# A change to a kernel

A Trainium2 kernel in Tile. Each change is traced through the code before it is run; then its result is given, and at the end why.

## The inputs

From the reference program:

~~~python
D_MODEL = 1024
BATCH = 1
SEQ = 2048
DEPTH = 2
DEC_BATCH = 8
DEC_SEQ = 8
PAST_LEN = 4096
PAGE_SIZE = 128
N_A = DEPTH // 2
N_B = DEPTH - N_A
D_RNN = D_MODEL
N_RNN_BLOCKS = 8
RNN_BLOCK = D_RNN // N_RNN_BLOCKS
CONV_W = 4
RGLRU_C = 8.0
N_HEADS = 16
HEAD_DIM = D_MODEL // N_HEADS
D_ATTN = N_HEADS * HEAD_DIM
Q_BLOCK = 128
EPS = 1e-6
kernel_name = "hawk_fox_yoco_step"
_drawn_inputs = setup_inputs
def setup_inputs(seed: int = 0) -> dict:
    key = jax.random.key(seed)
    ks = list(jax.random.split(key, 32))
    f32 = jnp.float32
    n_pages = PAST_LEN // PAGE_SIZE
    n_used = DEC_BATCH * n_pages
    n_pool = n_used + n_used // 4
    nrm = lambda k, s, sc: jax.random.normal(k, s, f32) * sc
    x_prompt = nrm(ks[0], (BATCH, SEQ, D_MODEL), 1.0)
    x_sample = nrm(ks[1], (DEC_BATCH, DEC_SEQ, D_MODEL), 1.0)
    b_f = jax.random.uniform(ks[2], (N_HEADS,), f32, 1.0, 6.0)
    cache_k = nrm(ks[3], (n_pool, PAGE_SIZE, N_HEADS, HEAD_DIM), 1.0)
    cache_v = nrm(ks[4], (n_pool, PAGE_SIZE, N_HEADS, HEAD_DIM), 1.0)
    cache_logf = jax.nn.log_sigmoid(nrm(ks[5], (n_pool, PAGE_SIZE, N_HEADS), 1.0) + b_f)
    state_rnn = nrm(ks[6], (N_A, DEC_BATCH, D_RNN), 0.5)
    state_conv = nrm(ks[7], (N_A, DEC_BATCH, CONV_W - 1, D_RNN), 1.0)
    page_table = jax.random.permutation(ks[8], n_pool)[:n_used].reshape(DEC_BATCH, n_pages).astype(jnp.int32)
    p_lam = jax.random.uniform(ks[9], (N_A, D_RNN), f32, 0.9, 0.999)
    return {
        "x_prompt": x_prompt,
        "x_sample": x_sample,
        "cache_k": cache_k,
        "cache_v": cache_v,
        "cache_logf": cache_logf,
        "state_rnn": state_rnn,
        "state_conv": state_conv,
        "page_table": page_table,
        "a_pre_norm": 1.0 + nrm(ks[10], (N_A, D_MODEL), 0.05),
        "a_post_norm": 1.0 + nrm(ks[11], (N_A, D_MODEL), 0.05),
        "a_w_in": nrm(ks[12], (N_A, D_MODEL, 2 * D_RNN), D_MODEL ** -0.5),
        "a_conv_w": nrm(ks[13], (N_A, CONV_W, D_RNN), CONV_W ** -0.5),
        "a_conv_b": nrm(ks[14], (N_A, D_RNN), 0.02),
        "a_w_ga": nrm(ks[15], (N_A, N_RNN_BLOCKS, RNN_BLOCK, RNN_BLOCK), RNN_BLOCK ** -0.5),
        "a_b_ga": nrm(ks[16], (N_A, D_RNN), 0.1),
        "a_w_gx": nrm(ks[17], (N_A, N_RNN_BLOCKS, RNN_BLOCK, RNN_BLOCK), RNN_BLOCK ** -0.5),
        "a_b_gx": nrm(ks[18], (N_A, D_RNN), 0.1),
        "a_lambda": jnp.log(p_lam) - jnp.log1p(-p_lam),
        "a_w_out": nrm(ks[19], (N_A, D_RNN, D_MODEL), D_RNN ** -0.5),
        "kv_norm": 1.0 + nrm(ks[20], (D_MODEL,), 0.05),
        "w_kv": nrm(ks[21], (D_MODEL, 2 * D_ATTN + N_HEADS), D_MODEL ** -0.5),
        "b_f": b_f,
        "b_pre_norm": 1.0 + nrm(ks[22], (N_B, D_MODEL), 0.05),
        "b_post_norm": 1.0 + nrm(ks[23], (N_B, D_MODEL), 0.05),
        "b_w_in": nrm(ks[24], (N_B, D_MODEL, 2 * D_ATTN), D_MODEL ** -0.5),
        "b_w_out": nrm(ks[25], (N_B, D_ATTN, D_MODEL), D_ATTN ** -0.5),
    }
def setup_inputs(seed=0):
    import zlib
    import numpy as np
    out = dict(_drawn_inputs(seed))
    spreads = {}
    factors = {}
    for name, (base, spread) in spreads.items():
        noise = np.random.default_rng([zlib.crc32(name.encode()), seed]).standard_normal(out[name].shape)
        drawn = base * np.exp(spread * noise) if base else spread * noise
        out[name] = __import__('jax').numpy.asarray(drawn.astype(out[name].dtype))
    for name, factor in factors.items():
        out[name] = (out[name] * factor).astype(out[name].dtype)
    return out
~~~

## The kernel

This version passes the check below. Parts that the changes do not touch are left out, as marked.

~~~python
from contextlib import ExitStack
from functools import partial
from itertools import islice
import concourse.bass as bass
import concourse.tile as tile
from concourse import mybir
from concourse.bass import ds
from concourse.masks import make_identity
from concourse._compat import with_exitstack
F32 = mybir.dt.float32
F32R = mybir.dt.float32r
I32 = mybir.dt.int32
# ... lines 13 to 17 left out
P = 128
D = 1024
KB = 8
SEQ = 2048
DB = 8
DS = 8
NSAMP = DB * DS
H = 16
HD = 64
# ... lines 27 to 29 left out
WC = 256 + H
EPS = 1e-6
RSQRT_MAGIC = 1597463007.0
CHUNKS_A = (1024, 1024)
A0_BUFS = 4
CHUNKS_B = (1024, 512, 512)
B_ORDER = [("k", 0)] + [("q", c) for c in range(4)] + [("k", 1), ("v", 0), ("v", 1), ("k", 2), ("k", 3), ("v", 2), ("v", 3)]
B_ORDER += [("g", c) for c in range(4)]
B_ENDS = B_ORDER[:9] + B_ORDER[12:] + B_ORDER[9:12]
SHARE = 1.13
SPAN = 0.9
LEAD = 18
RAMP = 8
NS = 3
SHARE0 = 2.0
LEFT = 16
# ... lines 46 to 52 stand in the diff
AFT = 14
class Turns:
    def __init__(self, nc, pattern):
        table = {"V": nc.vector, "G": nc.gpsimd, "A": nc.scalar}
        self.engines = [table[c] for c in pattern]
        self.i = 0
    def __call__(self):
        e = self.engines[self.i % len(self.engines)]
        self.i += 1
        return e
SYNC = mybir.DependencyInfo(mybir.DependencyClass.Sync, mybir.DependencyReason.DATA)
ORDER = mybir.DependencyInfo(mybir.DependencyClass.NoSync, mybir.DependencyReason.DATA)
def f(ap):
    return ap.bitcast(F32)
@with_exitstack
def tile_hawk_fox(
    ctx: ExitStack,
# ... lines 70 to 74 left out
):
    nc = tc.nc
    V, A, G, T, S = nc.vector, nc.scalar, nc.gpsimd, nc.tensor, nc.sync
    def cp(eng, out, in_):
        if eng is A:
            A.copy(out, in_)
        elif eng is G:
            G.tensor_scalar(out, in_, 1.0, 0.0, op0=ALU.mult, op1=ALU.add)
        else:
            V.tensor_copy(out, in_)
    def tt(eng, out, a, b, op):
        eng.tensor_tensor(out, a, b, op=op)
# ... lines 87 to 90 left out
    def paged():
        return tc.issue_after(place["S"]) if "S" in place else ExitStack()
    def together(mms, after=(), beside=False):
        first = mms[0]().ins
        for d in after:
            tc.add_manual_dep(first, d.ins.name, SYNC)
        if beside:
            behind("T", first)
        with tc.high_priority(), tc.issue_after(first):
            for mm in mms[1:]:
                mm()
# ... lines 102 to 111 left out
    class SC:
        def __init__(self, i, t0, n, width):
# ... lines 114 to 120 left out
            self.groups = [(lo, hi - lo) for lo, hi in zip(edges, edges[1:])]
            self.mh = max(w for _, w in self.groups)
# ... lines 123 to 131 left out
    for s in sca:
        s.oh, s.ol = ({c0: dt_(f"o{x}{s.i}_{c0}", [D, C]) for c0, C in s.groups} for x in "hl")
    xh_d, xl_d = (dt_(f"x{x}d", [CHUNKS_B[2] // P, P, KB, P]) for x in "hl")
    og_d = [dt_(f"ogd{qc}", [D, 512]) for qc in range(SEQ // 512)]
    x1s_d = dt_("x1s", [NSAMP, D])
    x1_d = dt_("x1", [SEQ, D])
    kd_d, qd_d = dt_("kd", [D, 2, SEQ]), dt_("qd", [D, 2, SEQ])
    sg_d = dt_("sgd", [D, SEQ])
    v_d = dt_("vd", [SEQ, D])
    nc_d = dt_("ncd", [H, 3, SEQ])
    ks_d, vs_d = dt_("ksd", [NSAMP, D]), dt_("vsd", [NSAMP, D])
    qs_d = dt_("qsd", [DB, 32, 4, KB, DS])
    pd_d = [dt_(f"pd{i}", [4, 32, 4, 512]) for i in range(2)]
    c_d = dt_("cd", [2, 4, 4, DB, NPG // 4, 256])
    cn_d = dt_("cnd", [H, NSAMP])
# ... lines 147 to 153 left out
    gv = ct("gv", [P, KB, 43])
    hb_ga, hb_gx = ct("hb_ga", [P, KB]), ct("hb_gx", [P, KB])
    nsp4, psp4 = ct("nsp4", [P, KB]), ct("psp4", [P, KB])
    bfB = ct("bfB", [P, H])
    halo = ct("halo", [P, KB, 3])
    G.memset(halo[:, :, :], 0.0)
    hcar = ct("hcar", [P, KB])
    G.memset(hcar[:, :], 0.0)
    ccar = ct("ccar", [H, 1])
    G.memset(ccar[:, :], 0.0)
    st_s = ct("st_s", [P, KB, 32])
    st_p = ct("st_p", [P, KB, 4])
    sgs = ct("sgs", [P, KB, NSAMP])
    oTs = ct("oTs", [P, KB, NSAMP])
# ... lines 168 to 170 left out
    def sbuf(es, name, side=None):
        return es.enter_context(tc.tile_pool(name=name, bufs=1, side=side, reuse_waits="tile"))
    def banks(es, name, n):
        return es.enter_context(tc.tile_pool(name=name, bufs=n, space=PSUM, reuse_waits="tile"))
    psum = {}
    def mmp(name="mm"):
        return psum["mm"].tile([P, 512], F32, name=name, tag="mm", bufs=4)
    def tpp(name="tp"):
        return psum["mm"].tile([P, 512], F32, name=name, tag="tp", bufs=2)
    small = ctx.enter_context(tc.tile_pool(name="small", bufs=4))
    def rsqrt(ss, m, scale, post=None, w=1):
        mt, y, t = (small.tile([P, 4], F32, name=f"nr_{c}", tag=f"nr_{c}")[:m, :w] for c in "myt")
        V.tensor_scalar(mt, ss, scale, EPS, op0=ALU.mult, op1=ALU.add)
        V.tensor_scalar(y.bitcast(I32), mt.bitcast(I32), -0.5, RSQRT_MAGIC, op0=ALU.mult, op1=ALU.add)
        for it in range(3):
            if w == 1:
                V.scalar_tensor_tensor(t, y, mt, y, op0=ALU.mult, op1=ALU.mult)
            else:
                tt(V, t, y, y, ALU.mult)
                tt(V, t, t, mt, ALU.mult)
            V.tensor_scalar(t, t, -0.5, 1.5, op0=ALU.mult, op1=ALU.add)
            if it == 2 and post is not None:
                V.scalar_tensor_tensor(y, y, post, t, op0=ALU.mult, op1=ALU.mult)
            else:
                tt(V, y, y, t, ALU.mult)
        return y
    def log1p_into(pool, out, e, shape):
# ... lines 198 to 201 left out
        tt(V, s_[:], s_[:], e, ALU.mult)
        tt(V, z_[:], s_[:], s_[:], ALU.mult)
        V.tensor_scalar(out, z_[:], 1.0 / 17, 1.0 / 15, op0=ALU.mult, op1=ALU.add)
        for c in (13, 11, 9, 7, 5, 3):
            tt(V, out, out, z_[:], ALU.mult)
            V.tensor_scalar(out, out, 1.0, 1.0 / c, op0=ALU.mult, op1=ALU.add)
        tt(V, out, out, z_[:], ALU.mult)
        V.scalar_tensor_tensor(out, out, 1.0, s_[:], op0=ALU.add, op1=ALU.mult)
        V.tensor_scalar(out, out, 2.0, 0.0, op0=ALU.mult, op1=ALU.add)
    lin = ExitStack()
    psum["dec"] = banks(ctx, "psd", 2)
    psum["mm"] = banks(lin, "mm0", 6)
    def prologue():
        with tc.tile_pool(name="pro", bufs=1, side="right") as pro:
            rows = pro.tile([43, D], F32, name="rows")
            S.dma_start(rows[0:1, :], a_pre_norm)
            S.dma_start(rows[1:5, :], a_conv_w[0])
            S.dma_start(rows[5:6, :], a_conv_b)
            S.dma_start(rows[6:7, :], a_b_ga)
            S.dma_start(rows[7:8, :], a_b_gx)
            S.dma_start(rows[8:9, :], a_lambda)
            S.dma_start(rows[9:10, :], kv_norm.rearrange("(o d) -> o d", o=1))
            S.dma_start(rows[10:11, :], b_pre_norm)
            S.dma_start(rows[11:35, :], state_conv[0].rearrange("b j d -> (b j) d"))
            S.dma_start(rows[35:43, :], state_rnn[0])
            tp = mmp()
            for k in range(KB):
                T.transpose(tp[:, k * 43:(k + 1) * 43], rows[:, k * P:(k + 1) * P], ident[:43, :43])
            V.tensor_copy(gv[:, :, :].rearrange("p k c -> p (k c)"), tp[:, :KB * 43])
            V.tensor_scalar(hb_ga[:, :], gv[:, :, 6], 0.5, 0.0, op0=ALU.mult, op1=ALU.add)
            V.tensor_scalar(hb_gx[:, :], gv[:, :, 7], 0.5, 0.0, op0=ALU.mult, op1=ALU.add)
            S.dma_start(bfB[:, :], b_f.rearrange("(o h) -> o h", o=1).broadcast_to([P, H]))
    def decays():
        lam = gv[:, :, 8]
        e = small.tile([P, KB], F32, name="sp_e", tag="sp_e")
        sp = small.tile([P, KB], F32, name="sp_l", tag="sp_l")
        V.scalar_tensor_tensor(e[:, :], lam, -1.0, lam, op0=ALU.mult, op1=ALU.max)
        A.activation(e[:, :], e[:, :], AF.Exp, scale=-1.0)
        log1p_into(small, sp[:], e[:], [P, KB])
        V.tensor_scalar(e[:, :], lam, -1.0, 0.0, op0=ALU.mult, op1=ALU.max)
        tt(V, sp[:, :], sp[:, :], e[:, :], ALU.add)
        V.tensor_scalar(nsp4[:, :], sp[:, :], -4.0, 0.0, op0=ALU.mult, op1=ALU.add)
        V.tensor_scalar(psp4[:, :], sp[:, :], 4.0, 0.0, op0=ALU.mult, op1=ALU.add)
    def cache_sums(pro):
# ... lines 246 to 251 left out
        for b4 in range(2):
            idx = pro.tile([P, 1], I32, name="idx", tag="idx", bufs=1)
            S.dma_start(idx[:, :], page_table[b4 * 4:(b4 + 1) * 4].rearrange("b (p o) -> (b p) o", o=1))
            lg = pro.tile([P, P, H], F32, name="lg", tag="lg", bufs=1)
# ... lines 256 to 260 left out
            yield
            tot = pro.tile([P, H], F32, name="tot", tag="tot", bufs=1)
# ... lines 263 to 281 left out
    class Later:
        def __init__(self):
            self.t, self.q = 0, []
        def after(self, d, fn):
            self.q.append((self.t + d, fn))
# ... lines 287 to 295 left out
    later = Later()
    def evac_pair(ph, pl, ps, engh=None, engl=None):
# ... lines 298 to 314 left out
    class Weights:
        def __init__(self, parts, g=None):
# ... lines 317 to 326 left out
        def split(self):
# ... lines 328 to 348 left out
    class Feed:
# ... lines 350 to 357 left out
        def split(self):
# ... lines 359 to 363 left out
    class Out:
# ... lines 365 to 376 left out
        def split(self, n):
# ... lines 378 to 388 left out
        def product(self, ps, m, j, oh, ol):
            mm3(ps[:m, :], lambda k: oh[:, k, :m], lambda k: ol[:, k, :m],
                lambda k: self.t[j * 4 + k // 2][0][:, k % 2, :], lambda k: self.t[j * 4 + k // 2][1][:, k % 2, :], KB)
# ... lines 392 to 395 left out
    def sumsq(pool, srcs, m):
        parts = small.tile([P, 2], F32, name="sq2", tag="sq2")
# ... lines 398 to 410 left out
    class Norm0:
# ... lines 412 to 425 left out
        def norm(self, n):
            todo = list(range(self.n, min(self.n + n, len(self.s.tiles))))
# ... lines 428 to 430 left out
            parts = small.tile([P, 2, 4], F32, name="sq8", tag="sq8")
# ... lines 432 to 447 left out
        def turned(self, xs, todo):
            while todo:
# ... lines 450 to 455 left out
                todo = self.norm(2)
                yield done
    def phase_a1(s, xs, a0, covered, feed, wk, out, then, begin):
# ... lines 459 to 504 left out
        def scan(n, c0, C, a, w, ti, tg):
# ... lines 506 to 519 left out
            oh = wk.tile([P, mh], F32R, name="oh", tag="oh", bufs=2)
            ol = wk.tile([P, mh], F32R, name="ol", tag="ol", bufs=2)
# ... lines 522 to 600 left out
    def states(s, pool):
        for st, cnt, done in ((st_s, 32, s.i == 0), (st_p, 4, s is sca[-1])):
            if not done:
                continue
            for j in range(2):
                so = pool.tile([32, 512], F32, name="so", tag="so")
                sl = slice(j * 512, (j + 1) * 512)
# ... lines 608 to 617 left out
    def phase_a2(s, out, pool, put):
        lds, yps = {}, {}
        def load(i):
# ... lines 621 to 623 left out
            oh = pool.tile([P, KB, P], F32R, name="ohT", tag="ohT", bufs=2)
            ol = pool.tile([P, KB, P], F32R, name="olT", tag="olT", bufs=2)
# ... lines 626 to 632 left out
        def product(i, j):
            col, m, samp, tok = s.tiles[i]
            ps = mmp("y")
            out.product(ps, m, j, lds[i][0], lds[i][1])
            yps[i, j] = ps
        def post(i):
# ... lines 639 to 641 left out
            x1 = pool.tile([P, D], F32, name="x1", tag="x1", bufs=2)
            ss = sumsq(pool, y, m)
            r = rsqrt(ss[:m], m, 0.25 / D, post=0.5)
            for j in range(2):
                sl = slice(j * 512, (j + 1) * 512)
# ... lines 647 to 652 left out
        def finish(i):
            col, m, samp, tok = s.tiles[i]
            xt = lds[i][2]
            dst = put(s.g0 + col)
            if len(dst) == 3:
                turn(xt, m, *dst)
            else:
                th = pool.tile([P, KB, P], F32R, name="thT", tag="thT")
                tl = pool.tile([P, KB, P], F32R, name="tlT", tag="tlT")
                turn(xt, m, th, tl, 0)
                for t, d in ((th, xh_d), (tl, xl_d)):
                    S.dma_start(d[dst[0] // P], f(t[:, :, :m]))
# ... lines 665 to 720 left out
    def phase_b(s, x, feed, nk, early, order):
# ... lines 722 to 725 left out
        with ExitStack() as es:
# ... lines 727 to 743 left out
            def token_major(kind, cc):
# ... lines 745 to 749 left out
                for i, (col, m, samp, tok) in enumerate(s.tiles):
# ... lines 751 to 759 left out
                    sl = slice(cc * 256, (cc + 1) * 256)
                    dst = (ks_flat if samp else kp_flat[tok:tok + m]) if isk else (vs_flat if samp else vp_flat[tok:tok + m])
# ... lines 762 to 831 left out
        G.affine_select(lb3, lb3, pattern=[[-DS, DB], [0, DS]], compare_op=ALU.is_ge, fill=0.0, base=0,
                        channel_multiplier=1)
        G.affine_select(lb3, lb3, pattern=[[DS, DB], [1, DS]], compare_op=ALU.is_ge, fill=0.0, base=0,
                        channel_multiplier=-1)
        ps = mmp("cn")
# ... lines 837 to 841 left out
        for _ in gen:
# ... lines 843 to 864 left out
    def decode(es, turns, nraw, nktr, ahead):
# ... lines 866 to 890 left out
        last, qbs = [], {}
        def bank(name, tag="d"):
            return psum["dec"].tile([P, 512], F32, name=name, tag=tag, bufs=1)
# ... lines 894 to 935 left out
        def keys(t, xs):
# ... lines 937 to 944 left out
            def scores(g, pp, kt):
                sp = bank("dS", "d" if ahead or pp == 0 else "o")
                def score(h, x, a):
                    blk = (h * 2 + x) * 32
                    return T.matmul(sp[a * 32:(a + 1) * 32, h * P:(h + 1) * P], qw[:, pp * 2 + h // 2, h % 2 * 2 + x, :],
                                    kt[:, :, a, blk:blk + 32], start=(x == 0), stop=(x == 1))
                together([partial(score, h, x, a) for h in range(4) for x in range(2) for a in range(4)], beside=True)
                sv = t.sc[:, g * 4:(g + 1) * 4, pp * 4:(pp + 1) * 4, :].rearrange("p n h i -> p h n i")
                tt(V, sv, sp[:, :].rearrange("p (h n i) -> p h n i", h=4, n=4), sv, ALU.subtract)
                V.tensor_reduce(gmx[:, g, pp * 4:(pp + 1) * 4], sv, axis=AX.XY, op=ALU.max)
            def new_scores(raw):
# ... lines 956 to 958 left out
                def score(h, x):
                    blk = (h * 2 + x) * 32
                    return T.matmul(sp[:32, h * DS:(h + 1) * DS], qw[:, h // 2, h % 2 * 2 + x, :], kx[:, blk:blk + DS],
                                    start=(x == 0), stop=(x == 1))
                together([partial(score, h, x) for h in range(8) for x in range(2)])
                tt(V, t.cn[:, :, :], sp[:DS, :64].rearrange("p (h j) -> p h j", h=8), t.cn[:, :, :], ALU.subtract)
                tt(V, t.cn[:, :, :], t.cn[:, :, :], maskN[:, :].unsqueeze(1).to_broadcast([DS, 8, DS]), ALU.add)
                V.tensor_reduce(gmx[:DS, 2, :], t.cn[:, :, :], axis=AX.X, op=ALU.max)
            for x in xs:
                g, n = divmod(x, 4)
                if n == 0:
                    t.kts = [pool.tile([P, 4, 4, 256], F32, name="ktr", tag="ktr", bufs=nktr) for _ in range(2)]
                raw, _ = pages(cache_k, b, hg, x)
# ... lines 972 to 974 left out
                for pp in range(2):
                    behind("V", V.transpose(t.kts[pp][:, n], raw[:, :, pp * 256:(pp + 1) * 256]).ins)
                    if n == 3:
                        dl.after(1 + pp, lambda g=g, pp=pp, kt=t.kts[pp]: scores(g, pp, kt))
# ... lines 979 to 981 left out
                    yield QK
        def softmax(t):
# ... lines 984 to 987 left out
            while dl.q:
                dl.tick()
                yield HOP
            V.tensor_reduce(mx[:, :8], gmx[:, :, :].rearrange("p g h -> p h g"), axis=AX.X, op=ALU.max)
            mp = bank("dm")
            T.transpose(mp[:, :P], mx[:, :], ident[:, :])
# ... lines 994 to 996 left out
            T.matmul(mp[:, P:P + 8], mr[:, :, :].rearrange("h a q -> h (a q)"), ident[:, :8], start=True, stop=True)
# ... lines 998 to 1001 left out
            yield 3 * HOP
            ss = pool.tile([P, 2, 8], F32, name="dss", tag="dss")
            tt(V, t.cn[:, :, :], t.cn[:, :, :], nm[:DS, :].unsqueeze(2).to_broadcast([DS, 8, DS]), ALU.add)
            A.activation(pn[:DS, :, :DS], t.cn[:, :, :], AF.Exp)
            V.tensor_reduce(ss[:DS, 1, :], pn[:DS, :, :DS], axis=AX.X, op=ALU.add)
            for j in range(4):
                for h in (2 * j, 2 * j + 1):
                    A.activation(t.sc[:, :, h, :], t.sc[:, :, h, :], AF.Exp, bias=nm[:, h:h + 1], accum_out=ss[:, 0, h:h + 1])
                if t.next:
                    place_q(*t.next, j)
                yield HOP
            tt(V, ss[:DS, 0, :], ss[:DS, 0, :], ss[:DS, 1, :], ALU.add)
            dg = pool.tile([P, 8, DS], F32, name="ddg", tag="ddg")
            tt(V, dg[:, :, :], ss[:, 0, :].unsqueeze(2).to_broadcast([P, 8, DS]),
               qmask[:, :].unsqueeze(1).to_broadcast([P, 8, DS]), ALU.mult)
            sp = bank("dsum")
            T.matmul(sp[:, :64], ones[:, :], dg[:, :, :].rearrange("p h q -> p (h q)"), start=True, stop=True)
# ... lines 1019 to 1023 left out
            if ahead:
                for _ in range(4):
                    yield 0
            sx = pool.tile([P, 4, 8, 8, DS], F32, name="sx", tag="sx")
            pd = pd_d[t.odd]
            with paged() if ahead else ExitStack():
# ... lines 1030 to 1035 left out
            A.copy(pc[:32, :].rearrange("p (h q) -> p h q", h=8), pt[:, :, :DS])
            t.sx = sx
        def values(t, xs):
# ... lines 1039 to 1043 left out
            def products(i, raw, came):
                def mm(d, a):
                    c = ((i + d) % 2 * 2 + a) * 32
                    return T.matmul(op[c:c + 32, :256], sx[:, d, i // 4, a * 4:(a + 1) * 4, :].rearrange("p h q -> p (h q)"),
                                    raw[:, d, a * 256:(a + 1) * 256],
                                    start=(i + d < 2), stop=(i + d == NPG - 1))
                together([partial(mm, d, a) for d in range(4) for a in range(2)], came, True)
            def new_products(raw):
                for a in range(2):
                    T.matmul(op[a * 32:(a + 1) * 32, :256], pc[:, a * 32:(a + 1) * 32], raw[:, a * 256:(a + 1) * 256],
                             start=False, stop=True)
            for x in xs:
                raw, came = t.raws.pop(0) if t.raws else pages(cache_v, b, hg, x)
                dl.after(2 if ahead and x == 0 else 1, lambda i=x * 4, raw=raw, came=came: products(i, raw, came))
                if x == 5:
                    t.rown = new_rows(vs_d, b, hg)
                yield 2 * PV
                dl.tick()
                yield 2 * PV
            if xs[-1] < 7:
                return
            dl.after(1, lambda: new_products(t.rown))
            dl.flush()
            ob = pool.tile([P, 256], F32, name="ob", tag="ob")
            A.copy(ob[:, :], op[:, :256])
            yield PV
            sp = bank("dres")
            for pr in range(4):
                T.matmul(sp[:, pr * 16:(pr + 1) * 16], ob[:, pr % 2 * P:(pr % 2 + 1) * P], sel[:, pr * 16:(pr + 1) * 16],
                         start=True, stop=True)
            for h2 in range(2):
# ... lines 1075 to 1077 left out
                tt(V, oTs[hp, hg * 4:(hg + 1) * 4, b * DS:(b + 1) * DS], pv_[:, :, h2, :], rv[:, :, h2, :], ALU.mult)
        def period(p, t, n):
# ... lines 1080 to 1082 left out
            for who, x in (("v", 5), ("k", 0), ("v", 6), ("k", 1), ("v", 7), ("k", 2), ("k", 3), ("v", 0), ("k", 4),
                           ("v", 1), ("k", 5), ("v", 2), ("k", 6), ("v", 3), ("k", 7), ("v", 4)):
                if (who, x) == ("v", 0):
                    yield from chain_
                if who == "k" and n:
                    yield from keys(n, [x])
                elif who == "v" and (t if x < 5 else p):
                    yield from values(t if x < 5 else p, [x])
                if x > 4 or who == "k" and x < 4:
                    yield from islice(chain_, 2)
        fetch_q(turns[0][0])
        for pr in range(4):
            place_q(*turns[0], pr)
        ts = [Turn(it) for it in range(len(turns))]
        begin(ts[0])
        yield from keys(ts[0], range(8))
        if ahead:
            for p, t, n in zip([None] + ts, ts, ts[1:] + [None]):
                yield from period(p, t, n)
            yield from values(ts[-1], [5, 6, 7])
        else:
            for t, n in zip(ts, ts[1:] + [None]):
                yield from softmax(t)
                yield from values(t, range(8))
                if n:
                    begin(n)
                    yield from keys(n, range(8))
    def attention(es):
        pool = sbuf(es, "att")
        ps3 = psum["att"]
        ops2 = ps3.tile([P, 512], F32, name="ops", tag="ops", bufs=1)
        ps3.tile([P, 512], F32, name="st", tag="st", bufs=2)
        pool.tile([P, 512], F32, name="acc", tag="acc", bufs=NACC)
        pool.tile([P, 512], F32, name="p", tag="p", bufs=NP)
        pool.tile([P, 512], F32, name="oT", tag="oT", bufs=5)
        pool.tile([P, 512], F32, name="sgt", tag="sgt", bufs=2)
        vvs = [pool.tile([P, 8, HD], F32, name=f"vvt{i}") for i in range(3)]
        kas = [pool.tile([P, SEQ // 2], F32R, name=f"ka{i}") for i in range(3)]
        kbs = [pool.tile([P, SEQ], F32R, name="kbt0")]
        qbs = [pool.tile([P, 512], F32R, name=f"qbt{i}") for i in range(NQ)]
        maskb = pool.tile([P, 512], F32, name="maskb")
        kbs.append(pool.tile([P, SEQ], F32R, name="kbt1"))
        for i in range(NQ):
            if i % 3 == 0 and i < 6:
                kb = kbs[i // 3]
                G.memset(f(kb[64:P, :]), 0.0)
                G.memset(f(kb[96:100, :]), 1.0)
# ... lines 1130 to 1134 left out
                G.affine_select(maskb[:, :], maskb[:, :], pattern=[[-1, 512]], compare_op=ALU.is_ge, fill=NEG, base=384,
                                channel_multiplier=1)
        identB, causal = (pool.tile([P, P], mybir.dt.bfloat16, name=n) for n in ("identB", "causal"))
        V.tensor_copy(identB[:, :], ident[:, :])
        G.memset(causal[:, :], 0.0)
        G.affine_select(causal[:, :], causal[:, :], pattern=[[1, P]], compare_op=ALU.is_ge, fill=NEG, base=0,
                        channel_multiplier=-1)
        sel = pool.tile([P, 4, P], F32R, name="sel16")
        rr = pool.tile([P, 512], F32R, name="r16")
        mrows = [pool.tile([P, P], F32, name=f"mrow{i}") for i in range(2)]
        for t in (f(sel[:, :, :]), f(rr[:, :]), mrows[0][:, :], mrows[1][:, :]):
            G.memset(t, 0.0)
        for h2 in range(2):
            tt(V, sel[:16, :, h2 * HD:(h2 + 1) * HD], ident[:16, h2 * 4:h2 * 4 + 4].unsqueeze(2).to_broadcast([16, 4, HD]),
# ... lines 1149 to 1156 stand in the diff
        def halves(h):
            return ((0, half), (half, SEQ)) if h == 0 else ((0, SEQ),)
        queue = [A]
        def load_keys(h):
            kb = kbs[h % 2]
            loaded.add(h)
# ... lines 1163 to 1175 stand in the diff
            queue[0].dma_start(f(qbs[u % NQ][0:64, :]), qd_d[h * HD:(h + 1) * HD, 0, qc * 512:(qc + 1) * 512])
        def load_low(u):
            if u < len(units):
                h, qc = units[u]
                qa = qas[u] = pool.tile([P, 512], F32R, name="qa", tag="qa", bufs=4)
                queue[0].dma_start(f(qa[:, :]), qd_d[h * HD:(h + 1) * HD, :, qc * 512:(qc + 1) * 512].rearrange("d x t -> (d x) t"))
        def top(u, j, ck):
            h, qc = units[u]
            assert h in loaded and u < done[1]
            kb, qb = kbs[h % 2], qbs[u % NQ]
            if (j, ck) == (0, 0):
                mxs[u] = small.tile([P, 4, 4], F32, name="mxs", tag="mxs")
            mx = mxs[u]
            w = 512 if ck < qc else (j + 1) * P
            ps = ps3.tile([P, 512], F32, name="sx", tag="sx", bufs=3)
            T.matmul(ps[:, :w], qb[0:96, j * P:(j + 1) * P], kb[0:96, ck * 512:ck * 512 + w], start=True, stop=True)
            if ck < qc:
# ... lines 1193 to 1196 left out
            if j == 3 and ck == qc:
                later.after(1, lambda: tops(u))
        def tops(u):
            h, qc = units[u]
            m = mrows[u % 2]
            V.tensor_reduce(m[:, :4], mxs.pop(u)[:, :, :qc + 1], axis=AX.X, op=ALU.max)
            def row():
                ps = ps3.tile([P, 512], F32, name="mps", tag="sx", bufs=3)
                T.transpose(ps[:, :P], m[:, :], ident[:, :])
                for j in range(4):
                    A.mul(qbs[u % NQ][96:100, j * P:(j + 1) * P], ps[:4, :P], less[:, j:j + 1])
            later.after(1, row)
        accs, a_l = [], Turns(nc, ADD)
        def finish(u, ops, acc):
            h, qc = units[u]
            pr, h2 = divmod(h, 2)
            if u % 8 == 0:
                oTs_["sums"] = pool.tile([P, 32], F32, name="sums", tag="sums", bufs=2)
            sums = oTs_["sums"]
            if h2 == 0:
                oTs_[qc] = pool.tile([P, 512], F32, name="oT", tag="oT", bufs=5)
            oT = oTs_[qc][h2 * HD:(h2 + 1) * HD, :].rearrange("d (a r c) -> d a r c", a=2, r=2)
            for r in range(2):
                A.copy(oT[:, :, r, :], ops[r * HD:(r + 1) * HD, :].rearrange("d (a c) -> d a c", a=2))
            accs.append((qc, acc))
            if len(accs) == 4 or h == H - 1:
                later.after(2, lambda todo=accs[:]: total(h2, sums, todo, h >= H - 2))
                accs.clear()
            if u >= len(units) - 4:
                later.after(5, lambda oT=[oTs_[qc]]: norm(pr, sums, qc, 1, oT))
            elif u % 8 == 7:
                later.after(5, lambda oT=[oTs_[c] for c in range(4)]: norm(pr, sums, 0, 4, oT))
        def total(h2, sums, todo, single):
            ps = ps3.tile([P, 512], F32, name="tot", tag="sx", bufs=3)
            for qc, acc in todo:
                T.matmul(ps[qc * 32:(qc + 1) * 32, :], ones[:, :32], acc[:, :], start=True, stop=True)
            cs = pool.tile([P, 512], F32, name="cs", tag="p", bufs=NP)
            rows = slice(0, P) if len(todo) == 4 else slice(qc * 32, (qc + 1) * 32)
            A.copy(cs[rows, :], ps[rows, :])
            if single:
                for qc, acc in todo:
                    j = qc * 2 + h2
                    S.dma_start(sums[j * 16:(j + 1) * 16, :], cs[qc * 32:qc * 32 + 1, :].rearrange("o (r c) -> o r c", r=16))
            else:
                S.dma_start(sums[h2 * HD:(h2 + 1) * HD, :], cs[:, :].rearrange("(q z) (r c) -> z q r c", z=32, r=16)[0])
        def norm(pr, sums, q0, n, oT):
# ... lines 1243 to 1246 left out
            tt(V, rs[1][ps_, :], sums[ps_, :], f(rs[0][ps_, :]), ALU.subtract)
# ... lines 1248 to 1250 left out
            def gate(qc, sg):
                ps = ps3.tile([P, 512], F32, name="rp", tag="sx", bufs=3)
                T.matmul(ps[:, :], sel[:, qc, :], rr[:, :], start=True, stop=True)
                tt(G, sg[:, :], sg[:, :], oT[qc - q0][:, :], ALU.mult)
                tt(V, sg[:, :], sg[:, :], ps[:, :], ALU.mult)
                def store():
                    with paged():
                        S.dma_start(og_d[qc][pr * P:(pr + 1) * P, :], sg[:, :])
                if n == 4:
                    later.after(AFT, store)
                else:
                    store()
            def fetch(qc):
                sg = pool.tile([P, 512], F32, name="sgt", tag="sgt", bufs=2)
                with paged():
                    S.dma_start(sg[:, :], sg_d[pr * P:(pr + 1) * P, qc * 512:(qc + 1) * 512])
                later.after(3, lambda: gate(qc, sg))
            for qc in range(q0, q0 + n):
                later.after((3 + 2 * (qc % 2) + (AFT + 7) * (qc // 2) if n == 4 else 2 * (qc - q0)), lambda qc=qc: fetch(qc))
        tasks = [(u, j, ck) for u, (h, qc) in enumerate(units) for j in range(4) for ck in range(qc + 1)]
        nks = [(qc + 1) * 4 for _, qc in units]
        start = [sum(nks[:u]) for u in range(len(units))]
        done = [0, 0, 0]
        def advance(tick):
            need = 0
            for u in range(len(units)):
                need = max(need, start[u] + nks[u] - 2 * max(0, start[u] - min(LEAD, RAMP + tick) - tick))
                if start[u] > tick + 40:
                    break
            while done[0] < min(need, len(tasks)):
                u, j, ck = tasks[done[0]]
                while done[1] <= min(u + 1, len(units) - 1):
                    load_unit(done[1])
                    done[1] += 1
                top(u, j, ck)
                done[0] += 1
# ... lines 1287 to 1302 stand in the diff
                wide[0] += 1
# ... lines 1304 to 1311 stand in the diff
                if tick < (start[v - 2] if v < 4 else min(max(start[v - 2], start[v - 3] + AFT), start[v] - 3)):
                    break
                with paged():
# ... lines 1315 to 1326 stand in the diff
                kx = slice(k % 8 * P, (k % 8 + 1) * P)
                ps = scores_bank()
                place["T"] = T.matmul(ps[:, lo:], ka[:, kx], qa[:, lo:], start=True, stop=False).ins
                T.matmul(ps[:, lo:], kb[:, ks], qb[:, lo:], start=False, stop=(k < qc * 4))
# ... lines 1331 to 1360 stand in the diff
                later.tick()
                if k + sum(nks[u - u % 4:u]) == 0 and h + 1 < H:
                    load_keys(h + 1)
                yield 4.1 * (512 - lo) * 0.42 + (done[0] - before) * 213
    lent, dec_done = {}, []
    rows = [(NSAMP, None, x1s_d[:, :], ys_flat)]
    rows += [(P, t, x1_d[t:t + P], yp_flat[t:t + P]) for t in range(SEQ - P, -1, -P)]
    proj = {}
    def project_ready(es):
        pool = sbuf(es, "projw", "right")
        proj["g"] = pool.tile([P, D], F32, name="bpostB")
        S.dma_start(proj["g"][:, :], b_post_norm.broadcast_to([P, D]))
        out = proj["out"] = Out(b_w_out[0], 0).place(pool)
        with ExitStack() as st:
# ... lines 1375 to 1377 left out
            for i in range(8):
                yield 2000
                out.split(i + 1)
    def project(es):
        bpostB, out = proj["g"], proj["out"]
        def tiled(t):
            return t.rearrange("p (k t) -> p k t", k=KB)
        def gated_rows(i, og):
            m, t, res, _ = rows[i]
            if t is None:
                tt(V, og[:, :, :m], oTs[:, :, :], sgs[:, :, :], ALU.mult)
            else:
                S.dma_start(og[:, :, :], og_d[t // 512][:, t % 512:t % 512 + P].rearrange("(k p) t -> p k t", p=P))
        def residual(i, x1):
            m, t, res, _ = rows[i]
            S.dma_start(x1[:m, :], res)
        def split(i, og, oh, ol):
            m = rows[i][0]
            cp(A, oh[:, :, :m], og[:, :, :m])
            tt(V, ol[:, :, :m], og[:, :, :m], f(oh[:, :, :m]), ALU.subtract)
        def post(i, pool, yps, x1, y):
            m, t, res, dst = rows[i]
            ss = sumsq(pool, yps, m)
# ... lines 1401 to 1419 stand in the diff
                fn(i, *(sets[i % 2][n] for n in names))
        for i in range(2):
            part(i, gated_rows, "og")
            part(i, residual, "x1")
        part(0, split, "og", "oh", "ol")
        for i in range(len(rows)):
            b = sets[i % 2]
            yps = []
            for j in range(2):
                ps = b["ps"](j)
                out.product(ps, rows[i][0], j, b["oh"], b["ol"])
                yps.append(ps)
                if j == 0:
                    part(i + 2, gated_rows, "og")
                    part(i + 1, split, "og", "oh", "ol")
            post(i, pool, yps, b["x1"], b["y"])
            part(i + 2, residual, "x1")
            if i == 3:
                later.flush()
    a_in = [[(0, a_w_in[0, :, n * P:(n + 1) * P]), (P, a_w_in[0, :, D + n * P:D + (n + 1) * P])] for n in range(KB)]
    b_cols = {"k": (w_kv, 0, 9), "v": (w_kv, D, 9), "q": (b_w_in[0], 0, 10), "g": (b_w_in[0], D, 10)}
    def b_in(order):
        todo = [([(0, src[:, c0 + c * 256:c0 + (c + 1) * 256])], g) for kind, c in order for src, c0, g in [b_cols[kind]]]
        todo[0][0].append((256, w_kv[:, 2 * D:]))
        return todo
    def recur(s, a0, xs, covered, ex, out, then, begin, ready=None):
        with ExitStack() as ek:
            wk = sbuf(ek, f"a1_{s.i}")
            xs.extend(alloc_groups(sbuf(ex, f"xa_{s.i}"), s, len(xs), len(s.groups)))
            feed = Feed([(a_in[n],) for n in range(KB)])
# ... lines 1450 to 1456 left out
            phase_a1(s, xs, a0, covered, feed, wk, out, turnover, begin)
    def shared(parts, nk, early=False):
        with ExitStack() as es:
            i = parts[0][0].i
            wpool["st"], wpool["ns"] = sbuf(es, f"wb_{i}"), 1 if i == 0 else NS
            feed = Feed([w for *_, order in parts for w in b_in(order)])
            feed.fetch()
            feed.fetch()
            for s, x, order in parts:
                yield from phase_b(s, x(), feed, nk, early, order)
    def steps(gen, n):
        for _ in range(n):
            next(gen)
    es0, es1, xe0, te0, wo = (ExitStack() for _ in range(5))
    a00 = Norm0(sca[0], sbuf(es0, "a0_0", "right"))
    todo = a00.norm(2)
    out = Out(a_w_out[0], 4)
    x0, a2 = [], []
    def turn0():
        es0.close()
        a2.append(phase_a2(sca[0], out, sbuf(te0, "a2_0", "right"), lambda g: (*x0, g)))
        out.place(sbuf(wo, "wo_0", "right"))
    xs = []
    recur(sca[0], a00.turned(xs, todo), xs, 0, ExitStack(), out, turn0, lambda: next(a2[0]), prologue)
# ... lines 1481 to 1483 left out
    turns = [(b, 0) for b in range(FIRST)]
    turns += [(b, hg) for b in range(DB) for hg in range(2) if (b, hg) not in turns]
    wslots[:] = [w for w in wslots if w[0] is wkept]
# ... lines 1487 to 1492 left out
    for make, name in ((lambda p: logf(scb[0], p), "z_0"), (cache_sums, "past")):
        with ExitStack() as es:
            for _ in make(sbuf(es, name, "right")):
# ... lines 1496 to 1499 left out
    dec = ExitStack()
    side = Side(decode(dec, turns[:FIRST], 2, 2, False))
    side.along(gen, FIRST * TURN / 320000 * SHARE0, 120 - done - LEFT)
    side.upto(1e12)
    dec.close()
    wst = sbuf(stage, "stage2", "right")
    a01 = Norm0(sca[1], sbuf(es1, "a0_1", "right"))
    todo = a01.norm(3)
    ex, xs = ExitStack(), []
    xs.extend(alloc_groups(sbuf(ex, "xg_1", "right"), sca[1], 0, 1))
    steps(gen, AHEAD)
    a01 = a01.turned(xs, todo)
# ... lines 1512 to 1515 left out
    wslots.append((wst, 3))
    xe1, te1, wo = ExitStack(), ExitStack(), ExitStack()
    out = Out(a_w_out[0], 4)
    x1, a2 = [], []
    lim, end = scb[1].g0, scb[1].g0 + scb[1].cols
    def turn1():
        es1.close()
        a2.append(phase_a2(sca[1], out, sbuf(te1, "a2_1", "right"),
                           lambda g: (*(t[:, (g - lim) // P] for t in x1), 0) if g < end else (g - end,)))
        out.place(sbuf(wo, "wo_1", "right"))
    recur(sca[1], a01, xs, covered, ex, out, turn1, lambda: next(a2[0]))
    xpool = sbuf(xe1, "xb1")
    x1.extend(xpool.tile([P, scb[1].cols // P, KB, P], F32R, name=f"x{x}", tag=f"x{x}") for x in "hl")
    drain(a2[0])
    wo.close()
    wslots[:] = [w for w in wslots if w[0] is wkept]
    def back():
        for j in range(4):
            for t, d in zip(x1, (xh_d, xl_d)):
                S.dma_start(f(t[:, j]), d[j])
        return x1
    gen = shared([(scb[1], lambda: x1, B_ENDS), (scb[2], back, B_ORDER)], 9)
    steps(gen, 6)
    te1.close()
# ... lines 1540 to 1546 stand in the diff
    side = Side(beside())
    share = SHARE * (16 - FIRST) * TURN / (1024 / 128 * 24 * 4112 * 0.42 + 950000)
    side.along(gen, share)
    xe1.close()
    wkeep.close()
    lin.close()
    psum["att"] = banks(att, "psa", 6)
    cost = sum(4.1 * 0.42 * (512 - max(0, k - qc * 4) * P) + 213 for qc in range(4) for k in range(4 * qc + 4)) * H
    side.along(attention(att), ((16 - FIRST) * TURN - side.spent) / (cost * SPAN))
    place.clear()
    side.upto(1e12)
    project(last)
    att.close()
    last.close()
# ... lines 1561 to 1565 left out
def build(inputs):
# ... lines 1567 to 1569 left out
    from concourse import mybir as _mybir
    nc = _bacc.Bacc("TRN2", target_bir_lowering=False, num_devices=1)
    arrays, args = {}, []
    for name in _INS:
        a = _np.ascontiguousarray(inputs[name])
        arrays[f"in_{name}_dram"] = a
        args.append(nc.dram_tensor(f"in_{name}_dram", a.shape, _mybir.dt.from_np(a.dtype), kind="ExternalInput").ap())
    for i, shape in enumerate(_OUTS):
        args.append(nc.dram_tensor(f"out_{i}_dram", shape, F32, kind="ExternalOutput").ap())
# ... lines 1579 to 1581 left out
def kernel(**inputs):
    from concourse.bass_utils import run_bass_kernel_spmd as _run
# ... lines 1584 to 1586 left out
~~~

## The check

Each version is built for the chip and then run in the instruction-level simulator with its race detector on. The run must end, and the outputs must be finite and agree with the reference within bounds. A version can fail by a data race, a semaphore race, a deadlock, NaN or inf, wrong values, a read of memory that it has not written, or a refusal by the build. The simulator fills memory that was never written with NaN and refuses most reads of bytes that still belong to an earlier tile. Tile gives a tile its slot at its first write; tiles of one tag take their slots in the order in which the code first writes them, while other ready work may be reordered; a deadlock over slots is found when the kernel is built. The race detector takes semaphore waits and drains, with what follows from them, as order. Queue order serves between TensorE's matmuls and transposes, except in the row-tile case below; on another engine it does not order a compute instruction's write after an earlier compute instruction's read, whatever the distance. It also counts as data races, when nothing orders them, two engines on one PSUM bank and 32-partition quadrant, reads included; two matmuls from different row tiles of one tiling mode into one bank and quadrant; and two Pool instructions in which different Q7 cores both read or both write the same 16 partitions, the cores being counted from each operand's start partition. A wait on an engine's compute instruction covers its earlier compute instructions. Most reads of SBUF or PSUM bytes last written under another tensor's name are refused, padding included.

## Change 1, to the kernel above

~~~diff
--- before.py
+++ after.py
@@ -46,7 +46,8 @@
 AHEAD = 8
 FIRST = 3
 NACC = 5
-NP = 6
+NP = 10
+GROUP = 8
 ADD = "G"
 OG = 1
 NQ = 6
@@ -1149,8 +1150,9 @@
                ident[:16, 8 + h2 * 4:12 + h2 * 4].unsqueeze(2).to_broadcast([16, 4, HD]), ALU.add)
         less = pool.tile([4, 4], F32, name="less")
         V.tensor_scalar(less[:, :], ident[:4, :4], -1.0, 0.0, op0=ALU.mult, op1=ALU.add)
-        lent["psum"], lent["res"], lent["high"] = ps3, f(kbs[0][:, :]), kas[0]
-        units = [(h, qc) for h in range(H) for qc in ((0, 1, 2, 3) if h == 0 else (3, 2, 1, 0))]
+        lent["psum"], lent["res"], lent["split"] = ps3, f(kbs[0][:, :]), (kas[0], kas[2])
+        lent["out"] = [vvs[i][:, :, :].rearrange("p k d -> p (k d)") for i in (0, 2)]
+        units = [(h, qc) for h in range(H) for qc in ((0, 1, 2, 3) if h % 2 == 0 else (3, 2, 1, 0))]
         qas, mxs, oTs_ = {}, {}, {}
         half = SEQ // 2
         loaded = set()
@@ -1163,13 +1165,14 @@
             for lo, hi in halves(h):
                 queue[0].dma_start(f(kb[0:64, lo:hi]), kd_d[h * HD:(h + 1) * HD, 1, lo:hi])
                 queue[0].dma_start(f(kb[64:67, lo:hi]), nc_d[h, :, lo:hi])
-        def lower(h, k):
+        def place_of(h, k):
             return h % 2 if k < 8 else 2
-        def load_part(h, k0, k1):
-            queue[0].dma_start(f(kas[lower(h, k0)][:, k0 % 8 * P:((k1 - 1) % 8 + 1) * P]),
-                               kd_d[h * HD:(h + 1) * HD, :, k0 * P:k1 * P].rearrange("d x t -> (d x) t"))
-            queue[0].dma_start(vvs[lower(h, k0)][:, k0 % 8:(k1 - 1) % 8 + 1, :],
-                               v_d[k0 * P:k1 * P, h * HD:(h + 1) * HD].rearrange("(k p) d -> p k d", p=P))
+        def load_ka(queue, h, k0, k1):
+            queue.dma_start(f(kas[place_of(h, k0)][:, k0 % 8 * P:((k1 - 1) % 8 + 1) * P]),
+                            kd_d[h * HD:(h + 1) * HD, :, k0 * P:k1 * P].rearrange("d x t -> (d x) t"))
+        def load_vv(queue, h, k0, k1):
+            queue.dma_start(vvs[place_of(h, k0)][:, k0 % 8:(k1 - 1) % 8 + 1, :],
+                            v_d[k0 * P:k1 * P, h * HD:(h + 1) * HD].rearrange("(k p) d -> p k d", p=P))
         def load_unit(u):
             h, qc = units[u]
             assert u < done[2] + NQ
@@ -1287,16 +1290,29 @@
         load_keys(0)
         tick = 0
         advance(-1)
-        load_part(0, 0, 8)
-        load_part(0, 8, 16)
+        for k in (0, 8):
+            load_ka(queue[0], 0, k, k + 8)
+            load_vv(queue[0], 0, k, k + 8)
         load_low(0)
         load_low(1)
         queue[0] = S
         for _ in range(3):
             later.tick()
             yield 300
-        ops = acc = None
-        pair = []
+        group, sums_of = [], {}
+        def products(todo):
+            def mm(u, k, lo, p, r):
+                h, qc = units[u]
+                a0 = (lo // P + 1 - r) // 2
+                return T.matmul(ops2[r * HD:(r + 1) * HD, u % 2 * 256 + a0 * P:u % 2 * 256 + 256],
+                                vvs[place_of(h, k)][:, k % 8, :],
+                                p[:, :].rearrange("p (a r c) -> p a r c", a=2, r=2)[:, a0:, r, :],
+                                start=(k == 0), stop=(k == nks[u] - 2 + r))
+            together([partial(mm, u, k, lo, p, r) for u, k, lo, p, _ in todo for r in range(2) if lo <= (2 + r) * P],
+                     [todo[-1][4]])
+            for u, k, *_ in todo:
+                if k == nks[u] - 1:
+                    finish(u, ops2[:, u % 2 * 256:u % 2 * 256 + 256], sums_of.pop(u))
         wide = [0]
         def scores_bank():
             if dec_done:
@@ -1304,8 +1320,15 @@
                 if wide[0] % 2:
                     return psum["dec"].tile([P, 512], F32, name="st", tag="do"[wide[0] // 2 % 2], bufs=1)
             return ps3.tile([P, 512], F32, name="st", tag="st", bufs=2)
-        lows = [2]
-        parts = sorted((h * 40 + t, h + 1, k0, k1) for h in range(H - 1) for t, k0, k1 in ((16, 0, 8), (46, 8, 12), (50, 12, 16)))
+        lows, parts = [2], []
+        for h in range(1, H):
+            steps_ = [(-24, S, load_ka, 0, 8), (-24, S, load_vv, 0, 8)]
+            if h % 2:
+                steps_ += [(1, A, load_ka, 8, 12), (2, A, load_ka, 12, 16), (4, A, load_vv, 8, 16)]
+            else:
+                steps_ += [(4, S, load_ka, 8, 12), (5, S, load_vv, 8, 12), (10, S, load_ka, 12, 16), (11, S, load_vv, 12, 16)]
+            parts += [(h * 40 + t, q, fn, h, k0, k1) for t, q, fn, k0, k1 in steps_]
+        parts.sort(key=lambda x: x[0])
         def loads():
             while lows[0] < len(units):
                 v = lows[0]
@@ -1315,12 +1338,13 @@
                     load_low(v)
                 lows[0] += 1
             while parts and tick >= parts[0][0]:
-                with paged():
-                    load_part(*parts.pop(0)[1:])
+                _, queue_, fn, *which = parts.pop(0)
+                with paged() if queue_ is S else ExitStack():
+                    fn(queue_, *which)
         for u, (h, qc) in enumerate(units):
             for k in range(nks[u]):
                 loads()
-                ka, kb = kas[lower(h, k)], kbs[h % 2]
+                ka, kb = kas[place_of(h, k)], kbs[h % 2]
                 qa, qb = qas[u], qbs[u % NQ]
                 lo = max(0, k - qc * 4) * P
                 ks = slice(k * P, (k + 1) * P)
@@ -1331,30 +1355,20 @@
                 if k >= qc * 4:
                     T.matmul(ps[:, lo:lo + P], identB[:, :], causal[:, :], start=False, stop=True)
                 done[2] = u + (k == nks[u] - 1)
+                p = pool.tile([P, 512], F32, name="p", tag="p", bufs=NP)
+                group.append((u, k, lo, p, A.activation(p[:, lo:], ps[:, lo:], AF.Exp)))
                 if k == 0:
-                    p = acc = pool.tile([P, 512], F32, name="acc", tag="acc", bufs=NACC)
+                    first = p
+                elif k == 1:
+                    acc = sums_of[u] = pool.tile([P, 512], F32, name="acc", tag="acc", bufs=NACC)
+                    tt(a_l(), acc[:, lo:], first[:, lo:], p[:, lo:], ALU.add)
+                    if lo:
+                        cp(G, acc[:, :lo], first[:, :lo])
                 else:
-                    p = pool.tile([P, 512], F32, name="p", tag="p", bufs=NP)
-                pair.append((k, lo, p, A.activation(p[:, lo:], ps[:, lo:], AF.Exp)))
-                def product(u=u, h=h, todo=pair, acc=acc, last=(k == nks[u] - 1)):
-                    nonlocal ops
-                    if todo[0][0] == 0:
-                        ops = ops2[:, u % 2 * 256:u % 2 * 256 + 256]
-                    def mm(k, lo, p, r):
-                        a0 = (lo // P + 1 - r) // 2
-                        return T.matmul(ops[r * HD:(r + 1) * HD, a0 * P:], vvs[lower(h, k)][:, k % 8, :],
-                                        p[:, :].rearrange("p (a r c) -> p a r c", a=2, r=2)[:, a0:, r, :],
-                                        start=(k == 0), stop=(last and k == todo[-1][0] - 1 + r))
-                    together([partial(mm, k, lo, p, r) for k, lo, p, _ in todo for r in range(2) if lo <= (2 + r) * P],
-                             [todo[-1][3]])
-                    for k, lo, p, _ in todo:
-                        if k:
-                            tt(a_l(), acc[:, lo:], acc[:, lo:], p[:, lo:], ALU.add)
-                    if last:
-                        finish(u, ops, acc)
-                if k % 4 == 3:
-                    later.after(2, product)
-                    pair = []
+                    tt(a_l(), acc[:, lo:], acc[:, lo:], p[:, lo:], ALU.add)
+                if len(group) == (GROUP if h < H - 1 else 4):
+                    later.after(2, partial(products, group))
+                    group = []
                 before = done[0]
                 advance(tick)
                 tick += 1
@@ -1401,19 +1415,16 @@
             r = rsqrt(ss[:m], m, 0.25 / D, post=0.5)
             for j in range(2):
                 sl = slice(j * 512, (j + 1) * 512)
-                V.scalar_tensor_tensor(y[:m, sl], yps[j][:m, :], r[:m, 0:1], bpostB[:m, sl], op0=ALU.mult, op1=ALU.mult)
-                tt(V if i == len(rows) - 1 and j == 1 else G, y[:m, sl], y[:m, sl], x1[:m, sl], ALU.add)
-                if i == len(rows) - 1:
-                    S.dma_start(dst[:, sl], y[:m, sl])
-            if i < len(rows) - 1:
-                S.dma_start(dst, y[:m, :])
+                V.scalar_tensor_tensor(y[j][:m, :], yps[j][:m, :], r[:m, 0:1], bpostB[:m, sl], op0=ALU.mult, op1=ALU.mult)
+                tt(V if i == len(rows) - 1 and j == 1 else G, y[j][:m, :], y[j][:m, :], x1[:m, sl], ALU.add)
+                S.dma_start(dst[:, sl], y[j][:m, :])
         pool = sbuf(es, "proje", "right")
         sets = [dict(og=pool.tile([P, KB, P], F32, name="ogT"), x1=pool.tile([P, D], F32, name="x1"),
                      oh=pool.tile([P, KB, P], F32R, name="ohT"), ol=pool.tile([P, KB, P], F32R, name="olT"),
-                     y=pool.tile([P, D], F32, name="yo"),
+                     y=[pool.tile([P, 512], F32, name=f"yo{j}") for j in range(2)],
                      ps=lambda j: psum["dec"].tile([P, 512], F32, name="y", tag="do"[j], bufs=1)),
-                dict(og=tiled(lent["res"][:, :D]), x1=lent["res"][:, D:], oh=tiled(lent["high"][:, :]),
-                     ol=pool.tile([P, KB, P], F32R, name="olT1"), y=pool.tile([P, D], F32, name="yo1"),
+                dict(og=tiled(lent["res"][:, :D]), x1=lent["res"][:, D:], oh=tiled(lent["split"][0][:, :]),
+                     ol=tiled(lent["split"][1][:, :]), y=lent["out"],
                      ps=lambda j: lent["psum"].tile([P, 512], F32, name="y", tag="st", bufs=2))]
         def part(i, fn, *names):
             if i < len(rows):
@@ -1540,7 +1551,7 @@
     stage.close()
     dec, att, last = ExitStack(), ExitStack(), ExitStack()
     def beside():
-        yield from decode(dec, turns[FIRST:], 5, 2, True)
+        yield from decode(dec, turns[FIRST:], 4, 2, True)
         dec.close()
         dec_done.append(True)
         yield from project_ready(last)
~~~

### Trace

1. The diff, in order.
 - Constants: `NP` 6→10, `GROUP = 8`.
 - `lent`: `kas[0]`, `kas[2]` for both splits, `vvs[0]`, `vvs[2]` for output, and even heads now run qc 0..3.
 - Loads: `load_ka` and `load_vv` separated, with `place_of` replacing `lower`.
 - Start of attention: same transfers through the new functions. `products` works on a group that may span units, in bank `ops2`.
 - `parts`: new ticks, on S or A queues.
 - Main loop: sums made immediately, `acc` first written at k == 1, groups of 8 (4 in the last head).
 - Projection: `y` becomes two halves, each stored. Set 1 uses lent tiles.
 - Decode: `nraw` 5→4.

2. Space. `p` grows by 4 × 512 × 4 = 8192 bytes per partition. A raw tile, read as `raw[:, :, pp * 256:...]` with four pages in dim 1, is 4 × 512 × 4 = 8192 bytes, and one fewer is held. The net is 0. The projection drops `olT1` and `yo1`, 8192 bytes, and its two halves equal the old `yo`. Space closes.

3. Do groups cross units legally in `ops2`? An even head has lengths 4, 8, 12, 16, an odd one 16, 12, 8, 4, each totalling 40 = 5 × 8. Group 0-7 of an even head holds all of qc 0 and k 0..3 of qc 1. Group 32-39 of an odd head holds k 4..7 of qc 1 and all of qc 0. No group holds three units, and none crosses a head. The columns are `u % 2 * 256`. `start=(k == 0)` clears bits over the whole bank on the quadrants the matmul writes, as the Trainium skill's PSUM page states, yet keeps data. `todo` is in tick order, so unit u's last matmul precedes u+1's clear, and u needs no further accumulation. `finish` then reads u's half, intact. Unit u+2 reuses that half only in a later group, traced after the copy. The skill's page also allows a synchronised read beside an open group.

4. Flags for short blocks. For lo = 384 only r = 1 is kept, with a0 = (3+0)//2 = 1, block 3. For lo = 128, r = 0 gives a0 = 1 and r = 1 gives a0 = 0, so only written columns of `p` are read. `stop` at nks-2 for r = 0 and nks-1 for r = 1 matches the last kept matmul.

5. Is `acc` fully written? At qc 0, k = 1, lo = 128: `acc[:, 128:]` gets first + p, and `cp(G, acc[:, :lo], first[:, :lo])` fills the rest. For other qc lo = 0. Pool accesses start at partition 0 on SBUF, so cores keep their own partitions. No NaN comes from here.

6. Do ten `p` slots suffice, with `cs` in the same tag? Taking `after(2)` as served on the second tick, the group ending at 39 is multiplied after 40, `finish` runs there, and `total` at 42. The tag order is p40, p41, p42, cs, p43..p48: exactly ten, then the products at 48 free p40 for p49. One `total` falls per 40 ticks before the last head. In the last head groups of 4 leave room. `Later.tick` is left out, but even one tick of extra delay leaves p40's product independent of p49, so no cycle appears.

7. `acc` has 5 slots. Four belong to a head, the fifth to the next head's unit 0. The sixth is first written at tick 45 for an even next head, after `total` at 42. For an odd next head it comes at 57. This also closes.

8. `oT` has 5 slots. A pair ends at 80 and `norm` runs at 85. Fetches come at 88, 90, 109, 111 (3, 5, 24, 26 later), and gates at 91, 93, 112, 114. The next pair finishes qc 0 at 88 (fifth slot), qc 1 at 96 (slot of old qc 0, gated 91), qc 2 at 104 (gated 93), qc 3 at 120 (gated 112). The new order of units matches allocation order. Lists for `norm` are captured before overwriting.

9. Are keys and values in place? For k < 8, head h loads at -24 into place h % 2, last read by head h-2, whose final products are traced at tick 0 of head h-1. For place 2 and odd h, the previous even head scores k = 15 at its tick 39. `load_ka` runs at 1 and 2, first use at tick 8. The old products are traced at the end of tick 0 and `load_vv` comes at 4, before products at 16. For even h, the old scores end at tick 27 of the odd head and the old products at tick 32. Loads at 4 and 5 precede k = 8 at tick 20, and 10 and 11 precede k = 12 at tick 36. Slices 8..12 and 12..16 give columns 0:512 and 512:1024.

10. Does `assert u < done[2] + NQ` survive short runs 8, 4, 4, 8, 12, 16 starting at 28, 36, 40, 44, 52, 64? Call the unit at 28 c. Tasks of c+3 begin at tick 23, loading c+4 while done[2] = c-1: c+4 < c+5. Tasks of c+4 begin at tick 29, loading c+5 while done[2] = c: below c+6. Tasks of c+5 begin at 39, with done[2] = c+2. It holds. Completions of c, c+1, c+2 come at 10, 18, 22, so `mrows[u % 2]` is not overwritten before `row`. Four `mxs` slots suffice. `load_low` comes at latest at start[v]-3, when v-4 is over.

11. Projection. `later` still holds the products for ticks 636-639 when `project` starts. They read k 0..3 of head 15, which is `vvs[1]`, not lent. `vvs[0]`, `kas[0]` and `kbs[0]` belong to head 14; `vvs[2]` and `kas[2]` are last needed by qc 2 of head 15, multiplied by tick 628. Types agree: F32R splits, F32 outputs of 512. Writes keep the tiles' own names, within tracked accesses, and `att.close()` follows `project`. Each half of `y` is stored from its own tile.

12. `nraw` 4: with delayed products, v0 is still live when k4 and v1 are fetched. `new_rows` lives from x = 5 to the flush. The lines that name its tag are left out. The size of `t.raws` is not printed, a remaining uncertainty.

13. Weighing: no fault follows from the printed lines. The riskiest new access is the read of unit u's half of `ops2` after u+1 has opened in the same bank. The ordered list in `together`, followed by `finish`, closes it. Lesser risks are the exactly full `p` tag and the raw count. The forecast is that the version passes.

Verdict before the run: it passes the check (chance of passing: 79 in 100).

### Result

The version passed the check. It also gave the right result on a Trainium2 chip.

## Why change 1 passed

A near version produced NaN or inf:

~~~text
NonfiniteError: ogd2_73 has 16384 nan elements, 12.5%
~~~

From that version to this one:

~~~diff
--- before.py
+++ after.py
@@ -1367,5 +1367,5 @@
                 else:
                     tt(a_l(), acc[:, lo:], acc[:, lo:], p[:, lo:], ALU.add)
-                if len(group) == GROUP:
+                if len(group) == (GROUP if h < H - 1 else 4):
                     later.after(2, partial(products, group))
                     group = []
~~~

The risk is the trace order of the last gated store to `og_d[2]` and the read of it in `project`. `if len(group) == (GROUP if h < H - 1 else 4):` keeps it right.

Head 15 starts at tick 600 and qc 2 ends at 627. With groups of 4, the products and `finish` run at 628, `norm` at 633, and `gate` with its store three ticks or slightly more later, before the last tick, 639. With groups of 8, the products wait for 631 and run at 632, `norm` at 637, `gate` at 640 or later. The store stays queued until `if i == 3: later.flush()`.

In that same trip, after j == 0, `part(i + 2, gated_rows, "og")` has already read row block 5: t = 1408, `og_d[2]`. That read is 1024 × 128 = 131072 elements. Pair 7's 128 rows × 128 columns are 16384, the message's 12.5%, never written at that point. The message names the buffer, and `gated_rows` is the only printed reader of it; its 131072 elements fit the count and the share. Parts of `Later` are left out, so the exact ticks rest on the rule that step 6 assumed.

Tile tracks accesses in trace order: a read traced before its writer gets no dependency on it. qc 1 and qc 0 are read only after the flush.

The trace in hindsight. The ordinary risks were closed by steps 3, 6, 8 and 9, and their recounts hold: ten `p` slots, gates at 91, 93, 112, 114. The deciding place was missed. Step 11 saw that `later` "still holds the products for ticks 636-639" but tested only the lent tiles, never whether the `og_d` stores precede `gated_rows`; step 13 named the `ops2` read as riskiest instead. Step 6 assumed the tick rule of `Later`, and step 12 rested on left-out lines for the raw tag and `t.raws`. The result settles the raw count and the full `p` tag for this build.

To carry over. When a change delays queued work by larger groups, follow the last unit through to its DRAM store and check that the store is traced before the next phase's read of that buffer, including reads placed before the flush.
